# A change to a kernel

A Trainium2 kernel in raw Bass. Each change is traced through the code before it is run; then its result is given, and at the end why.

## The inputs

From the reference program:

~~~python
D_MODEL = 2048
BATCH = 1
SEQ = 256
DEPTH = 1
CHUNK = 64
Q_BLOCK = 128
HEAD_DIM = 128
SB_HEADS = 8
DN_HEADS = 8
SB_WIDTH = SB_HEADS * HEAD_DIM
DN_WIDTH = DN_HEADS * HEAD_DIM
MIX_WIDTH = SB_WIDTH + DN_WIDTH
SHORT_CONV = 4
FFN_CONV = 3
D_FF = 5632
IN_COLS = 3 * SB_WIDTH + 4 * DN_WIDTH + 2 * DN_HEADS
EPS = 1e-6
kernel_name = "sb_gdn_hybrid_convffn_block"
_drawn_inputs = setup_inputs
def setup_inputs(seed: int = 0) -> dict:
    key = jax.random.key(seed)
    ks = jax.random.split(key, 20)
    f32 = jnp.float32
    nrm = lambda k, shape, s: jax.random.normal(k, shape, f32) * s
    gain = lambda k, shape: 1.0 + 0.05 * jax.random.normal(k, shape, f32)
    dt = jnp.exp(jax.random.uniform(ks[5], (DEPTH, DN_HEADS), f32, math.log(1e-3), math.log(1e-1)))
    return {
        "x": jax.random.normal(ks[0], (BATCH, SEQ, D_MODEL), f32),
        "w_in": nrm(ks[1], (DEPTH, D_MODEL, IN_COLS), D_MODEL ** -0.5),
        "sb_out_gain": gain(ks[2], (DEPTH, HEAD_DIM)),
        "dn_conv_w": nrm(ks[3], (DEPTH, SHORT_CONV, 3 * DN_WIDTH), SHORT_CONV ** -0.5),
        "dn_a_log": jnp.log(jax.random.uniform(ks[4], (DEPTH, DN_HEADS), f32, 1.0, 16.0)),
        "dn_dt_bias": dt + jnp.log(-jnp.expm1(-dt)),
        "dn_out_gain": gain(ks[6], (DEPTH, HEAD_DIM)),
        "w_out": nrm(ks[7], (DEPTH, MIX_WIDTH, D_MODEL), MIX_WIDTH ** -0.5),
        "ln_mix_pre": gain(ks[8], (DEPTH, D_MODEL)),
        "ln_mix_post": gain(ks[9], (DEPTH, D_MODEL)),
        "w_up": nrm(ks[10], (DEPTH, D_MODEL, 2 * D_FF), D_MODEL ** -0.5),
        "ffn_conv_w": nrm(ks[11], (DEPTH, FFN_CONV, 2 * D_FF), FFN_CONV ** -0.5),
        "ffn_conv_b": nrm(ks[12], (DEPTH, 2 * D_FF), 0.01),
        "w_down": nrm(ks[13], (DEPTH, D_FF, D_MODEL), D_FF ** -0.5),
        "ln_ffn_pre": gain(ks[14], (DEPTH, D_MODEL)),
        "ln_ffn_post": gain(ks[15], (DEPTH, D_MODEL)),
    }
def setup_inputs(seed=0):
    import zlib
    import numpy as np
    out = dict(_drawn_inputs(seed))
    spreads = {}
    factors = {'dn_out_gain': 2.669, 'ffn_conv_b': 7.09}
    for name, (base, spread) in spreads.items():
        noise = np.random.default_rng([zlib.crc32(name.encode()), seed]).standard_normal(out[name].shape)
        drawn = base * np.exp(spread * noise) if base else spread * noise
        out[name] = __import__('jax').numpy.asarray(drawn.astype(out[name].dtype))
    for name, factor in factors.items():
        out[name] = (out[name] * factor).astype(out[name].dtype)
    return out
~~~

## The kernel

This version passes the check below. Parts that the changes do not touch are left out, as marked.

~~~python
from contextlib import ExitStack
import numpy as np
import concourse.bass as bass
from concourse import mybir
P = 128
T = 256
D = 2048
KT = D // P
DFF = 5632
FT = DFF // P
HEADS = 8
NJ = T // P
EPS = 1e-6
QSCALE = float(P) ** -0.5
GROUP = 4
CHUNK_K = 4
CHUNK = 2048
RAW = 4
# ... lines 19 to 25 stand in the diff
BH = HEADS // BATCHES
FEAT_GROUPS = 10
IN_GROUPS = 14
OUT_GROUPS = 4
SKIPPED = 4 * (IN_GROUPS - FEAT_GROUPS + OUT_GROUPS)
UP_STEPS = FT // GROUP
# ... lines 32 to 42 left out
ALL_UNITS = HEADS * NJ
GROUP_TILE = [8, 0, 16, 12, 4, 20, 32, 36, 40, 44]
CONV_GROUPS = 6
SILU_PLACE = [28, 44, 58, 76, 92, 115]
CONV_AT = [(3, 5, 7, 10)] + [(1, 3, 5, 7)] * 2 + [(1, 4, 7, 10)] * 2 + [(1, 3, 5, 8)]
def token_banks(g):
# ... lines 49 to 55 stand in the diff
        PLACE["kk", _b, _g] = _l + 2 + _g
        PLACE["low", _b, _g] = _l + 4 + _g
        PLACE["qk", _b, _g] = _l + 13 + _g
        PLACE["qa", _b, _g] = _l + 14 + _g
        PLACE["qt", _b, _g] = _l + 17 + _g
# ... lines 61 to 70 left out
        PLACE[_name, _b] = _l + _n
# ... lines 72 to 86 left out
def hybrid_block_kernel(nc, x, x_tok, wts, w_ba, post_gains, head_gains, dn_conv, dn_gate, ffn_cw, ffn_cb,
# ... lines 88 to 93 left out
    with ctx:
        def sb(name, shape, dt=f32):
            return ctx.enter_context(nc.sbuf_tensor(name, shape, dt))
        def sem(name):
            return ctx.enter_context(nc.semaphore(name))
        half = sb("half", [P, 4, T])
        ident = sb("ident", [P, P])
        ones = sb("ones", [P, P])
        ssq = sb("ssq", [P, 2, NJ, NB])
        stat = sb("stat", [P, 4, NJ])
        part_sum = sb("part_sum", [P, 2, NJ])
        dcw = sb("dcw", [P, 4, 24])
# ... lines 106 to 112 stand in the diff
        x_in = sb("x_in", [P, GAINS + KT * T])
        gains = x_in[:, 0:GAINS].rearrange("p (a k) -> p a k", k=KT)
        xfeat = x_in[:, GAINS:GAINS + KT * T].rearrange("p (k t) -> p k t", t=T)
        res = x_in[:, GAINS:GAINS + KT * T].rearrange("p (j d) -> p j d", j=NJ)
        raw = sb("raw", [P, RAW, CHUNK])
        w_hi = sb("w_hi", [P, RING, PIECE], f32r)
        w_lo = sb("w_lo", [P, RING, PIECE], f32r)
        halfs = [half[:, i, :] for i in range(4)]
        base = (nc.sbuf_base + 63) // 64 * 64
        xhl = nc.alloc_sbuf_tensor_at("xhl", [P, KT, 2, T], f32r, offset=base)
# ... lines 123 to 147 left out
        neg1 = checker[:, 1, :]
        dm1_first = cut(BH * P).rearrange("p (i n) -> p i n", n=P)
        pos_block = cut(P)
        terms = cut(UNITS * BASE).rearrange("p (u i) -> p u i", i=BASE)
        base_cols = cut(UNITS * BASE).rearrange("p (u i) -> p u i", i=BASE)
# ... lines 153 to 158 stand in the diff
        bb = cut(2 * 4 * P).rearrange("p (b u n) -> p b u n", b=2, n=P)
        block_l = arena[:, b0:b0 + BASE * BH * BASE].rearrange("p (j u i) -> p j u i", j=BASE, i=BASE)
        osb = cut(UNITS * P).rearrange("p (u n) -> p u n", n=P)
        otok = [osb, bb.rearrange("p b u n -> p (b u) n")]
        dm1 = [dm1_first, bb[:, 0, :, :]]
        ba_both = squares.rearrange("p u n -> p (u n)")[0:32, 0:T]
        grow = cut(P)[0:ALL_UNITS, :]
        hgains = cut(2 * P).rearrange("p (a n) -> p a n", n=P)
# ... lines 167 to 172 left out
        xcopy = arena[:, a0 + T:a0 + T + NJ * D].rearrange("p (j d) -> p j d", j=NJ)
        wba = arena[:, 48 * T:48 * T + KT * 16].rearrange("p (k n) -> p k n", n=16)
# ... lines 175 to 191 left out
        ps = [ctx.enter_context(nc.psum_tensor(f"bank{i}", [P, 512], f32)) for i in range(8)]
        raw_full = [sem(f"raw_full{i}") for i in range(RAW)]
        hi_ready = sem("hi_ready")
        lo_ready = sem("lo_ready")
        piece_used = sem("piece_used")
        half_ready = sem("half_ready")
        bank_free = sem("bank_free")
        out_done = sem("out_done")
        T_ = dict()
        def s(name):
            if name not in T_:
                T_[name] = sem(name)
            return T_[name]
# ... lines 205 to 209 left out
        SO_TOK = [spb[:, i, 768:1024] for i in range(4)]
        ZB = [ps[4], ps[5], ps[6], ps[7]]
# ... lines 212 to 229 left out
        def gate_rows_of(b):
            return col[:, GCUM, block_n(b)].rearrange("p (u o) -> p u o", o=1).to_broadcast([P, UNITS, P])
        def last_gate_rows(b):
            return col[:, GCUM, block_n(b)].rearrange("p (i j o) -> p i j o", j=NJ, o=1)[:, :, 1, :].to_broadcast([P, BH, P])
        block = ctx.enter_context(nc.Block())
        NX = 4
# ... lines 236 to 255 stand in the diff
            sp.dma_start(res, x_tok).then_inc(s("x_tok_in"), 16)
            follow(PLACE["grow"])
            sp.wait_ge(s("grow_sb"), 1)
            sp.dma_start(gate_rows, grow).then_inc(s("gate_rows_in"), 16)
            sp.wait_ge(s("gate_rows_in"), 16)
            sp.dma_start(dm.rearrange("p h t -> p (h t)"),
                         gate_rows.rearrange("(a n) t -> a (n t)", a=1).to_broadcast([P, HEADS * T])
                         ).then_inc(s("dm_in"), 16)
            for b in range(BATCHES):
                follow(PLACE["store", b] + 1)
                sp.wait_ge(s("low_ready"), 2 * b + 2)
                for i in range(NBLK):
                    rows_ = slice(i * BASE, (i + 1) * BASE)
                    sp.dma_start(scratch[b].rearrange("p (u i) -> p u i", i=BASE)[rows_], ltri[rows_, 0:BH, rows_]
                                 ).then_inc(s("scratch_in"), 16)
                follow(PLACE["store", b] + 5)
                sp.wait_ge(s("scratch_in"), 16 * NBLK * (b + 1))
                for jh in range(2):
                    rows_ = slice(jh * BASE // 2, (jh + 1) * BASE // 2)
                    sp.dma_start(block_l[:, rows_].rearrange("p j u i -> p (j u i)"),
                                 scratch[b].rearrange("(n j) (o x) -> n o j x", j=BASE, o=1)[:, :, rows_, :].rearrange(
                                     "n o j x -> n o (j x)").to_broadcast([NBLK, BASE, BASE * BH * BASE // 2])
                                 ).then_inc(s(f"block_in{jh}"), 16)
            follow(16 * IN_GROUPS)
            with sp.Fori(IN_CHUNKS // RAW, CHUNKS // RAW) as i:
                for slot in range(RAW):
                    sp.wait_ge(lo_ready, i * (4 * RAW) + 4 * (slot + 1 - RAW))
                    sp.dma_start(raw[:, slot, :], wts[bass.ds(i * RAW + slot, 1), :, :].rearrange("a p n -> p (a n)")
                                 ).then_inc(raw_full[slot], 16)
            for j in range(NJ):
                for c in range(NB):
                    sp.wait_ge(s("y_ready"), NB * j + c + 1)
                    sp.dma_start(out[:, j, c * 512:(c + 1) * 512], res[:, j, c * 512:(c + 1) * 512]
                                 ).then_inc(out_done, 16)
            sp.wait_ge(out_done, 16 * NJ * NB)
        @block.gpsimd
        def _(pool):
            n = [0]
            def step(ins):
                n[0] += 1
# ... lines 296 to 301 stand in the diff
            step(pool.memset(triu[:, :], 1.0))
            pool.affine_select(out=triu[:, :], in_=triu[:, :], compare_op=ALU.is_ge, fill=0.0, base=0,
                               pattern=[[1, P]], channel_multiplier=-1).then_inc(s("const_ready"), 1)
            step(pool.memset(pos_block[:, :], 1.0))
# ... lines 306 to 311 left out
            for lv in range(LEVELS):
                w = BASE << lv
                na = P // (2 * w)
                for side in range(2):
# ... lines 316 to 319 left out
                    last = pool.affine_select(out=m, in_=m, compare_op=ALU.is_ge, fill=0.0, base=first + w - 1,
# ... lines 321 to 323 left out
            last.then_inc(s("checker_ready"), 1)
            at = [-1]
            def follow(place):
                while at[0] < place:
                    at[0] += 1
                    g, j = divmod(at[0] - 13, 16)
                    if j < GROUP and 0 <= g < FEAT_GROUPS:
                        n_ = 4 * g + j
                        pool.wait_ge(bank_free, n_ + 5)
                        if n_ == 0:
                            pool.wait_ge(s("x_scale"), 1)
                        tile = proj[:, GROUP_TILE[g] + j, :]
                        query = 1 if 32 <= GROUP_TILE[g] < 40 else 0
                        pool.tensor_tensor(tile, tile, token_scale[:, query, :], ALU.mult).then_inc(s("scaled"), 1)
# ... lines 338 to 353 left out
            def z_gain(b):
                for j in range(NJ):
                    pool.wait_ge(s("tok_evac"), 4 + 2 * b + j + 1)
                    v = ztok[:, j, 512 * b:512 * b + 512].rearrange("p (a c) -> p a c", c=P)
                    pool.tensor_tensor(v, v, each(hgains[:, 1, :]), ALU.mult).then_inc(s("z_gain"), 1)
# ... lines 359 to 390 left out
            def up_scale(g):
                for q in range(GROUP):
                    pool.wait_ge(bank_free, g * 4 + (q + 5 - SKIPPED))
                    tile = fhist[:, q, 2:2 + T]
                    pool.tensor_tensor(tile, tile, token_scale[:, 0, :], ALU.mult).then_inc(s("up_scaled"), 1)
            def act_lo(i):
                for q in range(GROUP):
                    pool.wait_ge(s("act_hi"), i * 4 + (q + 1))
                    k = slice(i * 4 + q, i * 4 + q + 1) if isinstance(i, int) else bass.ds(i * 4 + q, 1)
# ... lines 400 to 406 left out
                up_scale(i * 2 + (UG + 2))
            up_scale(UG + 2 * UP_STEPS - 1)
            act_lo(UP_STEPS - 1)
        @block.scalar
# ... lines 411 to 419 stand in the diff
                                     ).then_inc(hi_ready, 1)
            def halves(n, j, b, used):
                act_e.wait_ge(piece_used, used)
                act_e.wait_ge(bank_free, n + 1)
                nc.scalar.activation(halfs[j % 4], ps[b][:, T:2 * T], ACT.Copy).then_inc(half_ready, 1)
            def group_halves(g, j, skipped):
                halves(g * 4 + (j - skipped), j, j, g * 16 + (RING + 12 + j + 1))
# ... lines 427 to 432 left out
            def token_evac(g):
                n_ = g - FEAT_GROUPS
                for j in range(NJ):
                    if j == 0:
                        act_e.wait_ge(s("tok_mm"), n_ + 1)
                    else:
                        act_e.wait_ge(piece_used, RING + 16 * (g + 1))
                    dst, func = (vtok, ACT.Copy) if n_ < 2 else (ztok, ACT.Silu)
                    nc.scalar.activation(dst[:, j, 512 * (n_ % 2):512 * (n_ % 2) + 512], ps[token_banks(g)[j]][:, :], func,
                                         scale=stat[:, 3, j:j + 1]).then_inc(s("tok_evac"), 1)
            at = [-1]
            def follow(place):
                while at[0] < place:
                    at[0] += 1
                    p = at[0]
                    g, r = divmod(p, 16)
                    if p < 16 * IN_GROUPS:
                        split(g, AHEAD + r)
                    if (p - 13) % 16 < GROUP and 13 <= p < 16 * FEAT_GROUPS + 1:
                        group_halves((p - 13) // 16, (p - 13) % 16, 0)
                    if 1 <= g <= CONV_GROUPS:
                        if r + 1 in CONV_AT[g - 1]:
                            conv_first(g - 1, CONV_AT[g - 1].index(r + 1))
                    if p in SILU_PLACE:
                        c = SILU_PLACE.index(p)
                        t0 = GROUP_TILE[c]
                        act_e.wait_ge(s("conv_done"), 4 * c + 4)
                        nc.scalar.activation(proj[:, t0:t0 + 4, :], conv[:, :, :], ACT.Silu).then_inc(s("silu_done"), 1)
                    if r == 0 and g > FEAT_GROUPS:
                        token_evac(g - 1)
            def conv_first(c, j):
                t = GROUP_TILE[c] + j
                act_e.wait_ge(s("scaled"), 4 * c + j + 1)
                if c:
                    act_e.wait_ge(s("silu_done"), c)
                else:
                    act_e.wait_ge(s("small_in"), 32)
# ... lines 470 to 493 stand in the diff
            act_e.dma_start(fcw[:, :, :], ffn_cw).then_inc(s("ffn_in"), 16)
            act_e.dma_start(fcb[:, :], ffn_cb).then_inc(s("ffn_in"), 16)
            act_e.wait_ge(s("wba_in"), 16)
# ... lines 497 to 507 stand in the diff
            nc.scalar.activation(stat[:, 3, :], stat[:, 3, :], ACT.Sqrt).then_inc(s("row_root"), 1)
            n = [0]
            def step(ins):
                n[0] += 1
                ins.then_inc(s("act_step"), 1)
                act_e.wait_ge(s("act_step"), n[0])
            follow(PLACE["ba_turn"] + 2)
            act_e.wait_ge(s("ba_sb"), 1)
            act_e.wait_ge(s("gate_in"), 16)
            nc.scalar.activation(gate[:, 2, :], gate[:, 0, :], ACT.Exp).then_inc(s("gate_act"), 1)
            nc.scalar.activation(col[:, BETA, :], col[:, B_RAW, :], ACT.Exp, scale=-1.0).then_inc(s("gate_act"), 1)
            step(nc.scalar.activation(col[:, E_A, :], col[:, A_RAW, :], ACT.Abs))
            step(nc.scalar.activation(col[:, E_A, :], col[:, E_A, :], ACT.Exp, scale=-1.0))
            nc.scalar.activation(col[:, LN_A, :], col[:, E_A, :], ACT.Ln, bias=1.0).then_inc(s("gate_act"), 1)
            follow(PLACE["gcum"] + 1)
# ... lines 523 to 525 left out
            def decay(b):
# ... lines 527 to 530 left out
                nc.scalar.activation(dm1[b], dm1[b], ACT.Exp, scale=-1.0).then_inc(s("dexp"), 1)
# ... lines 532 to 536 left out
            for b in range(BATCHES):
                h0 = BH * b
                for g in range(2):
# ... lines 540 to 544 left out
                    for r in range(0, 4, 2):
                        u = 4 * g + r
                        nc.scalar.activation(kd[:, u // 2, :], ps[4 + g][:, r * P:(r + 1) * P], ACT.Copy,
                                             scale=c_(KE, 8 * b + u))
# ... lines 549 to 591 left out
                nc.scalar.activation(state, ps[5][:, :], ACT.Copy).then_inc(s("s_sb"), 1)
# ... lines 593 to 604 left out
                nc.scalar.activation(v_new[1], ps[5][:, :], ACT.Copy).then_inc(s("v1_sb"), 1)
# ... lines 606 to 612 left out
            def sb_exp(h):
# ... lines 614 to 617 left out
                nc.scalar.activation(SP[h % BH], SP[h % BH], ACT.Exp, scale=-1.0).then_inc(s("sb_e"), 1)
# ... lines 619 to 632 left out
            def sb_hi(h):
                follow(PLACE["ot", h] + 1)
                act_e.wait_ge(s("ot_mm"), h + 1)
                nc.scalar.activation(mix[:, 4 + h, 0, :], ZB[h % BH][:, T:2 * T], ACT.Copy).then_inc(s("sb_hi"), 1)
            def z_hi(b, g):
                act_e.wait_ge(s("zturn_mm"), 2 * b + g + 1)
                slot = (12 if b else 0) + 2 * g
                nc.scalar.activation(mix[:, slot:slot + 2, 0, :],
                                     ps[2 * b + g].rearrange("p (i t) -> p i t", t=T), ACT.Copy).then_inc(s("z_hi"), 1)
# ... lines 642 to 667 left out
            def out_squares(c, tokens):
                for j in tokens:
                    if j == 0:
                        act_e.wait_ge(s("tok_mm"), IN_GROUPS - FEAT_GROUPS + c + 1)
                    else:
                        act_e.wait_ge(piece_used, RING + 16 * (IN_GROUPS + c + 1))
# ... lines 674 to 680 left out
            def first_hi(j):
                for i in range(2):
                    act_e.wait_ge(s("ht_mm" if j else "first_mm"), i + 1)
                    for kk in range(2):
                        k = 2 * i + kk
                        nc.scalar.activation(xhl[:, k, 0, j * P:(j + 1) * P],
                                             ps[4 + i][:, (2 * kk + j) * P:(2 * kk + j + 1) * P], ACT.Copy,
                                             scale=gains[:, 1, k:k + 1]).then_inc(s("hn_hi" if j else "first_hi"), 1)
# ... lines 689 to 708 left out
            def hidden_hi(c):
                for i in range(2):
                    act_e.wait_ge(s("ht_mm"), 2 * c + i + 1)
                    for kk in range(2):
                        k = 4 * c + 2 * i + kk
                        nc.scalar.activation(xhl[:, k, 0, :], ps[4 + 2 * (c % 2) + i][:, kk * T:(kk + 1) * T], ACT.Copy,
                                             scale=gains[:, 1, k:k + 1]).then_inc(s("hn_hi"), 1)
# ... lines 716 to 722 left out
            act_e.wait_ge(s("h_ready"), NJ * NB)
            act_e.wait_ge(s("m_sq"), NJ * NB)
            for j in range(NJ):
                nc.scalar.activation(hsq[:, j, :], res[:, j, :], ACT.Square, accum_out=stat[:, 1, j:j + 1]).then_inc(s("h_sq"), 1)
            slots(UG, 9, 13)
            act_e.wait_ge(s("row_inv"), 2)
            nc.scalar.activation(stat[:, 1, :], stat[:, 1, :], ACT.Sqrt).then_inc(s("row_root"), 1)
# ... lines 730 to 736 left out
            def act_hi(i, q):
                act_e.wait_ge(s("prod_ready"), i * 4 + (q + 5))
                nc.scalar.activation(act[:, bass.ds(i * 4 + q, 1), 0, :].rearrange("p a t -> p (a t)"),
                                     prod[:, q % 2, :], ACT.Copy).then_inc(s("act_hi"), 1)
# ... lines 741 to 759 left out
            def down_squares(c, tokens):
                for j in tokens:
                    if j == 0:
                        act_e.wait_ge(s("tok_mm"), IN_GROUPS - FEAT_GROUPS + OUT_GROUPS + c + 1)
                    else:
                        act_e.wait_ge(piece_used, RING + 4 * DC + FT * (c + 1))
# ... lines 766 to 774 left out
            act_e.wait_ge(piece_used, RING + 4 * DC)
# ... lines 776 to 783 left out
            for j in range(NJ):
# ... lines 785 to 787 left out
                nc.scalar.activation(stat[:, 2, j:j + 1], ssq[:, 1, j, NB - 1:NB], ACT.Sqrt, scale=1.0 / D,
                                     bias=part_sum[:, 1, j:j + 1]).then_inc(s("row_root"), 1)
        @block.vector
        def _(dve):
# ... lines 792 to 797 left out
            def split(g, i):
                slot, quarter = (i // 4) % RAW, i % 4
                dve.wait_ge(hi_ready, g * 16 + (i + 1))
                V.tensor_tensor(w_lo[:, i % RING, :], raw[:, slot, quarter * PIECE:(quarter + 1) * PIECE],
                                w_hi[:, i % RING, :].bitcast(f32), ALU.subtract).then_inc(lo_ready, 1)
            def added(n_, j, b, out_):
                dve.wait_ge(half_ready, n_ + 1)
# ... lines 805 to 810 stand in the diff
                t = GROUP_TILE[c] + j
                dve.wait_ge(s("conv_first"), n_ + 1)
                for lag in range(1, 4):
                    if lag > 1:
                        dve.wait_ge(s("conv_step"), 2 * n_ + lag - 1)
                    V.scalar_tensor_tensor(conv[:, j, lag:T], proj[:, t, 0:T - lag], dcw[:, 3 - lag, t:t + 1],
                                           conv[:, j, lag:T], ALU.mult, ALU.add
                                           ).then_inc(s("conv_done") if lag == 3 else s("conv_step"), 1)
            def follow(place):
                while at[0] < place:
                    at[0] += 1
                    p = at[0]
                    g, r = divmod(p, 16)
                    if p < 16 * IN_GROUPS:
                        split(g, AHEAD + r)
                    if (p - 13) % 16 < GROUP and 13 <= p < 16 * FEAT_GROUPS + 1:
                        g_, j = divmod(p - 13, 16)
                        added(4 * g_ + j, j, j, proj[:, GROUP_TILE[g_] + j, :])
                    if 1 <= g <= CONV_GROUPS and r in CONV_AT[g - 1]:
                        conv_tile(g - 1, CONV_AT[g - 1].index(r))
            def input_lo(q, part=range(4)):
                for k in (4 * q + kk for kk in part):
# ... lines 833 to 840 stand in the diff
            split(0, 5)
            input_lo(2)
            follow(2)
            for half_ in range(2):
                input_lo(3, range(2 * half_, 2 * half_ + 2))
# ... lines 846 to 848 left out
            V.tensor_tensor(wba_hl[:, :, 1, :], wba[:, :, :], wba_hl[:, :, 0, :].bitcast(f32), ALU.subtract
# ... lines 850 to 854 left out
            dve.wait_ge(s("x_sq"), NJ)
            step(V.tensor_scalar(stat[:, 3, :], stat[:, 3, :], 1.0 / D, EPS, ALU.mult, ALU.add))
            V.reciprocal(stat[:, 3, :], stat[:, 3, :]).then_inc(s("row_inv"), 1)
            follow(12)
# ... lines 859 to 865 stand in the diff
            follow(PLACE["scale"])
            dve.wait_ge(s("x_sum"), 1)
            V.tensor_copy(token_scale[:, 0, :], ps[4][:, 0:T])
            V.tensor_scalar(token_scale[:, 1, :], ps[4][:, 0:T], QSCALE, None, ALU.mult).then_inc(s("x_scale"), 1)
            follow(PLACE["ba_turn"] + 1)
            dve.wait_ge(s("gate_in"), 16)
            dve.wait_ge(s("ba_turn"), 1)
            logit = col[:, B_RAW:B_RAW + 2, :].rearrange("p x (h j) -> p (x h) j", j=NJ)
            part = col[:, E_A:E_A + 2, :].rearrange("p x (h j) -> p (x h) j", j=NJ)
            for j in range(NJ):
                step(V.tensor_scalar(part[:, :, j], ps[6][:, 64 * j + 16:64 * j + 32], stat[:, 3, j:j + 1], None, ALU.mult))
            for j in range(NJ):
                step(V.scalar_tensor_tensor(logit[:, :, j], ps[6][:, 64 * j:64 * j + 16], stat[:, 3, j:j + 1],
                                            part[:, :, j], ALU.mult, ALU.add))
            def per_head(v):
                return v.rearrange("p (h o) -> p h o", o=1).to_broadcast([P, HEADS, NJ])
            def by_head(name):
                return col[:, name, :].rearrange("p (h j) -> p h j", j=NJ)
            V.tensor_tensor(by_head(A_RAW), by_head(A_RAW), per_head(gate[:, 1, :]), ALU.add).then_inc(s("ba_sb"), 1)
            follow(PLACE["gate"])
# ... lines 886 to 898 left out
            V.tensor_copy(grow, ps[6][0:ALL_UNITS, 2 * P:3 * P]).then_inc(s("grow_sb"), 1)
# ... lines 900 to 907 left out
            for b in range(BATCHES):
# ... lines 909 to 916 left out
                V.tensor_scalar(col[:, CNEG, bn], col[:, CPOS, bn], -1.0, None, ALU.mult).then_inc(s("k_norm"), 1)
# ... lines 918 to 940 left out
                for i in range(1, BASE):
# ... lines 942 to 944 left out
                    if i == 6:
                        dve.wait_ge(s("k_root"), b + 1)
                        V.tensor_tensor(col[:, KC, bn], col[:, KN, bn], col[:, CPOS, bn], ALU.mult).then_inc(s("k_scale"), 1)
# ... lines 948 to 969 left out
                for lv in range(LEVELS):
# ... lines 971 to 973 left out
                    V.tensor_tensor(xb, ps[4].rearrange("p (u n) -> p u n", n=P),
                                    checker[:, lv:lv + 1, :].to_broadcast([P, BH, P]), ALU.mult).then_inc(s("x_sb"), 1)
# ... lines 976 to 1035 left out
            for r in range(BATCHES):
# ... lines 1037 to 1045 left out
                dve.wait_ge(s("small_in"), 32)
# ... lines 1047 to 1073 left out
            def residual(src, row, j, a_, b_, ready):
                v, r_ = src[:, j, a_:b_], res[:, j, a_:b_]
                V.scalar_tensor_tensor(r_, v, stat[:, row, j:j + 1], r_, ALU.mult, ALU.add).then_inc(s(ready), 1)
            def hidden(j, c):
                residual(mixo, 0, j, c * 512, (c + 1) * 512, "h_ready")
            def partial_sum(a, squares_, done):
                dve.wait_ge(s(squares_), NJ * (NB - 1))
                step(V.tensor_reduce(part_sum[:, a, :], ssq[:, a, :, 0:NB - 1], mybir.AxisListType.X, ALU.add))
                V.tensor_scalar(part_sum[:, a, :], part_sum[:, a, :], 1.0 / D, EPS, ALU.mult, ALU.add).then_inc(s(done), 1)
# ... lines 1083 to 1150 left out
            for j in range(NJ):
                V.tensor_scalar(diag[:, j, :], ident[:, :], stat[:, 1, j:j + 1], None, ALU.mult).then_inc(s("h_diag"), 1)
# ... lines 1153 to 1161 left out
            def ffn_conv(i, part, q):
# ... lines 1163 to 1167 left out
                dve.wait_ge(s("up_scaled"), i * 8 + (4 * part + q + 1))
                col = bass.ds(i * 4 + (part * FT + q), 1)
                for k in range(3):
# ... lines 1171 to 1173 left out
                    else:
                        dve.wait_ge(s("fconv_step"), i * 24 + (12 * part + 3 * q + k))
# ... lines 1176 to 1197 left out
            V.memset(mark[:, 0:1], 0.0).then_inc(s("gelu_done"), 2)
            V.memset(mark[:, 1:2], 0.0).then_inc(s("prod_ready"), 4)
            V.memset(mark[:, 2:3], 0.0).then_inc(s("act_lo"), 2)
# ... lines 1201 to 1220 left out
            for j in range(NJ):
# ... lines 1222 to 1226 left out
                V.reciprocal(stat[:, 2, j:j + 1], stat[:, 2, j:j + 1]).then_inc(s("y_inv"), 1)
# ... lines 1228 to 1236 left out
        def _(pe):
            M = nc.tensor.matmul
            def tile_piece(g, r, skipped, operand=None):
                q, j = divmod(r, GROUP)
                pe.wait_ge(lo_ready, g * 16 + (r + 1))
                if q == 0:
                    pe.wait_ge(bank_free, g * 4 + (j + 1 - skipped))
                def high(kk):
                    k = CHUNK_K * q + kk
                    return M(ps[j][:, :], w_hi[:, r % RING, kk * P:(kk + 1) * P], xhl[:, k, :, :].rearrange("p a t -> p (a t)"),
                             start=(k == 0), stop=(k == KT - 1), skip_group_check=True)
                def low(kk):
                    return M(ps[j][:, 0:T], w_lo[:, r % RING, kk * P:(kk + 1) * P], xhl[:, CHUNK_K * q + kk, 0, :],
                             start=False, stop=False, skip_group_check=True)
                for kk in range(0, CHUNK_K, 2):
                    if operand is not None:
                        operand(kk)
                    high(kk)
                    low(kk)
                    low(kk + 1)
                    last = high(kk + 1)
                last.then_inc(piece_used, 1)
            def group(g):
                for r in range(16):
                    tile_piece(g, r, SKIPPED)
            def token_piece(p, hl, banks, first, last_, second_tile=None):
                pe.wait_ge(lo_ready, p + 1)
                for j in range(NJ):
                    bank, t = ps[banks[j]], slice(j * P, (j + 1) * P)
                    if j and second_tile is not None:
                        second_tile()
                    M(bank[:, :], hl[:, 0, t], w_hi[:, p % RING, :], start=first, stop=False, skip_group_check=True)
                    M(bank[:, :], hl[:, 0, t], w_lo[:, p % RING, :], start=False, stop=False, skip_group_check=True)
                    ins = M(bank[:, :], hl[:, 1, t], w_hi[:, p % RING, :], start=False, stop=last_,
                            skip_group_check=True)
# ... lines 1272 to 1297 stand in the diff
                    if g < FEAT_GROUPS:
                        tile_piece(g, r, 0)
                        continue
                    if r == 0 and g < FEAT_GROUPS + 2:
                        pe.wait_ge(bank_free, 4 * FEAT_GROUPS + 2 + 2 * (g - FEAT_GROUPS))
                    elif r == 0:
# ... lines 1304 to 1311 stand in the diff
                pe.wait_ge(s("wba_lo"), 1)
                for k in range(4 * q, 4 * q + 4):
                    last = M(ps[5][0:32, :], wba_hl[:, k, :, :].rearrange("p a n -> p (a n)"),
                             xhl[:, k, :, :].rearrange("p a t -> p (a t)"), start=(k == 0), stop=(k == KT - 1),
                             skip_group_check=True)
            last.then_inc(s("ba_mm"), 1)
            follow(PLACE["stat"])
            pe.wait_ge(s("const_ready"), 1)
            pe.wait_ge(s("x_diag"), NJ)
            M(ps[4][:, 0:T], ones[:, :], xdiag.rearrange("p j c -> p (j c)"), start=True, stop=True).then_inc(s("x_sum"), 1)
            follow(PLACE["ba_turn"])
            pe.wait_ge(s("ba_sum"), 1)
            pe.wait_ge(s("const_ready"), 2)
            for j in range(NJ):
                last = nc.tensor.transpose(ps[6][:, 64 * j:64 * j + 32], ba_both[:, j * P:(j + 1) * P], ident[0:32, 0:32])
            last.then_inc(s("ba_turn"), 1)
            follow(PLACE["gcum"])
            pe.wait_ge(s("const_ready"), 3)
            pe.wait_ge(s("g_col"), 1)
            M(ps[6][:, 0:16], triu[:, :], col[:, GATE, :], start=True, stop=True)
            M(ps[6][:, 16:32], ones[:, :], col[:, GATE, :], start=True, stop=True).then_inc(s("gcum_mm"), 1)
# ... lines 1333 to 1336 left out
            def turn(src, bank, done):
                for r in range(4):
                    last = nc.tensor.transpose(bank[:, r * P:(r + 1) * P], src(r), ident[:, :])
                last.then_inc(s(done), 1)
            def x_mm(b, lv):
                follow(PLACE["x", b, lv])
                pe.wait_ge(s("f_ready"), (LEVELS + 1) * b + lv + 1)
                for i in range(BH):
                    last = M(ps[4][:, i * P:(i + 1) * P], ltri[:, i, :], both_halves(turned_at, i, lv),
                             start=True, stop=True)
                last.then_inc(s("x_mm"), 1)
            def y_mm(b, lv):
# ... lines 1349 to 1351 left out
                for i in range(BH):
                    last = M(ps[6][:, i * P:(i + 1) * P], xb[:, i, :], both_halves(grown_at, i, lv), start=True, stop=True)
                last.then_inc(s("y_mm"), 1)
            def each_head(bank, lhs, rhs, done):
                for i in range(BH):
                    last = M(bank[:, i * P:(i + 1) * P], lhs(i), rhs(i), start=True, stop=True)
                last.then_inc(s(done), 1)
            for b in range(BATCHES):
# ... lines 1360 to 1371 left out
                for g in range(2):
# ... lines 1373 to 1377 left out
                    for r in range(4):
                        k_ = chunk(1, 4 * g + r)
                        last = M(ps[6 + g][:, r * P:(r + 1) * P], k_, k_, start=True, stop=True)
                    last.then_inc(s("a_mm"), 1)
                for g in range(2):
# ... lines 1383 to 1385 left out
                    for r in range(4):
                        u = 4 * g + r
                        last = M(ps[4 + g][:, r * P:(r + 1) * P], chunk(1, u), chunk(0, u), start=True, stop=True)
                    last.then_inc(s("qk_mm"), 1)
# ... lines 1390 to 1401 left out
                def part(v):
# ... lines 1403 to 1420 left out
            def sb_z(h):
# ... lines 1422 to 1426 left out
                M(zb[:, T:T + P], proj[:, 40 + h, P:T], proj[:, 32 + h, P:T], start=False, stop=True,
                  skip_group_check=True).then_inc(s("z_mm"), 1)
# ... lines 1429 to 1436 left out
            def sb_av(h):
# ... lines 1438 to 1443 left out
                M(zb[:, P:T], at_[:, T:T + P], vtok[:, 1, hs], start=False, stop=True).then_inc(s("av_mm"), 1)
            def sb_ot(h):
                follow(PLACE["ot", h])
                pe.wait_ge(s("so_tok"), h + 1)
                for j in range(NJ):
                    js = slice(j * P, (j + 1) * P)
                    last = nc.tensor.transpose(ZB[h % BH][:, T + j * P:T + (j + 1) * P], SO_TOK[h % BH][:, js], ident[:, :])
                last.then_inc(s("ot_mm"), 1)
# ... lines 1452 to 1478 left out
            def by_token_tile(pieces, banks, between=None):
                for j in range(NJ):
                    bank, t = ps[banks[j]], slice(j * P, (j + 1) * P)
                    for i, (p, hl) in enumerate(pieces):
                        last_ = i == len(pieces) - 1
                        if j == 0:
                            pe.wait_ge(lo_ready, p + 1)
                        M(bank[:, :], hl[:, 0, t], w_hi[:, p % RING, :], start=False, stop=False, skip_group_check=True)
                        M(bank[:, :], hl[:, 0, t], w_lo[:, p % RING, :], start=False, stop=False, skip_group_check=True)
                        ins = M(bank[:, :], hl[:, 1, t], w_hi[:, p % RING, :], start=False, stop=last_,
                                skip_group_check=True)
                        if j and i == 4 and between is not None:
                            between()
                        if j:
                            ins.then_inc(piece_used, 1)
# ... lines 1494 to 1512 left out
            def hidden_t(c, i, tokens):
                for kk in range(2):
                    for j in tokens:
                        k = 4 * c + 2 * i + kk
                        last = nc.tensor.transpose(ps[4 + 2 * (c % 2) + i][:, (2 * kk + j) * P:(2 * kk + j + 1) * P],
                                                   res[:, j, k * P:(k + 1) * P], ident[:, :])
                return last
            def hidden_tiles(c):
                pe.wait_ge(s("h_ready"), HIDDEN_AT[c])
                if c >= 2:
                    pe.wait_ge(s("hn_lo"), 4 * (c - 1))
                for i in range(2):
                    if c < 2:
                        pe.wait_ge(s("m_evac"), 2 * c + 6)
                    hidden_t(c, i, range(NJ)).then_inc(s("ht_mm"), 1)
            def first_turn():
                pe.wait_ge(s("m_evac"), 6)
# ... lines 1530 to 1536 stand in the diff
                both = ps[r].rearrange("p (a t) -> p a t", a=2)[:, :, t]
                def high(k):
                    return M(both, w_hi[:, r % RING, k * P:(k + 1) * P], xhl[:, k, :, t], start=(j == 0 and k == 0),
                             stop=False, skip_group_check=True)
                def low(k):
# ... lines 1542 to 1547 stand in the diff
                    low(k + 1)
                    last = high(k + 1)
                if j:
# ... lines 1551 to 1562 stand in the diff
                    hidden_tiles(1)
            def hidden_operand(r):
                return lambda kk: pe.wait_ge(s("hn_lo"), r + kk + 2)
            for r in range(GROUP, 16):
                tile_piece(UG, r, SKIPPED, hidden_operand(r) if r % 4 == 0 else None)
# ... lines 1568 to 1570 left out
            M(ps[4][:, 0:T], ones[:, :], diag.rearrange("p j c -> p (j c)"), start=True, stop=True
# ... lines 1572 to 1577 left out
            for c in range(NB):
                if c == 2:
                    pe.wait_ge(bank_free, DC + 4 - SKIPPED)
                for k in range(FT if c < NB - 1 else FT - RING):
# ... lines 1582 to 1587 left out
def weight_chunks(w_in, w_out, w_up, w_down):
# ... lines 1589 to 1596 left out
    sb, dn = w_in[:, :3 * HEADS * P], w_in[:, 3 * HEADS * P:]
# ... lines 1598 to 1608 left out
def kernel(**inputs):
# ... lines 1610 to 1617 left out
    w_ba = w_in[:, proj_cols:].reshape(KT, P, 16).transpose(1, 0, 2)
# ... lines 1619 to 1644 left out
~~~

## The check

Each version is built for the chip and then run in the instruction-level simulator with its race detector on. The run must end, and the outputs must be finite and agree with the reference within bounds. A version can fail by a data race, a semaphore race, a deadlock, NaN or inf, wrong values, a read of memory that it has not written, or a refusal by the build. The simulator fills memory that was never written with NaN and refuses most reads of bytes that still belong to an earlier tile. The race detector takes semaphore waits and drains, with what follows from them, as order. Queue order serves between TensorE's matmuls and transposes, except in the row-tile case below; on another engine it does not order a compute instruction's write after an earlier compute instruction's read, whatever the distance. It also counts as data races, when nothing orders them, two engines on one PSUM bank and 32-partition quadrant, reads included; two matmuls from different row tiles of one tiling mode into one bank and quadrant; and two Pool instructions in which different Q7 cores both read or both write the same 16 partitions, the cores being counted from each operand's start partition. A wait on an engine's compute instruction covers its earlier compute instructions. Most reads of SBUF or PSUM bytes last written under another tensor's name are refused, padding included.

## Change 1, to the kernel above

~~~diff
--- before.py
+++ after.py
@@ -19,7 +19,7 @@
 PIECE = CHUNK // 4
 RING = 8
 AHEAD = 6
-FIRST_WARM = 4
+FP32_PIECES = 2
 GAINS = 2 * KT
 HIDDEN_AT = [3, 4, 6, 8]
 BATCHES = 2
@@ -49,7 +49,7 @@
     return (2 * (g % 2), 2 * (g % 2) + 1)
 def down_bank(c, j):
     return (4 + 2 * c + j) % 8
-PLACE = {"ba": 10, "stat": 15, "ba_turn": 17, "scale": 16, "gate": 20, "gcum": 25, "grow": 28}
+PLACE = {"ba": 11, "stat": 15, "ba_turn": 17, "scale": 16, "gate": 20, "gcum": 25, "grow": 28}
 for _b, _l in enumerate((37, 104)):
     for _g in range(2):
         PLACE["kt", _b, _g] = _l + _g
@@ -106,7 +106,7 @@
         fcw = sb("fcw", [P, 3, 2 * FT])
         fcb = sb("fcb", [P, 2 * FT])
         gate = sb("gate", [P, 3, HEADS])
-        mark = sb("mark", [P, 4])
+        mark = sb("mark", [P, 6])
         token_scale = sb("token_scale", [P, 2, T])
         line = 512
         pad = sb("pad", [P, (-nc.sbuf_base - 4 * GAINS) % line // 4])
@@ -153,6 +153,7 @@
         block_row = cut(BASE)
         triu = cut(P)
         kd = cut(BH * P).rearrange("p (i n) -> p i n", n=P)
+        zero = kd[:, 0, :]
         b0 = used[0]
         squares = cut(UNITS * P).rearrange("p (u n) -> p u n", n=P)
         xb = squares[:, 0:BH, :]
@@ -236,20 +237,31 @@
         @block.sync
         def _(sp):
             for q in range(NX):
-                a_, b_ = (GAINS + 4 * T * q if q else 0), GAINS + 4 * T * (q + 1)
-                sp.dma_start(x_in[:, a_:b_], x[:, a_:b_]).then_inc(s(f"x_in{q}"), 16)
+                a_, b_ = GAINS + 4 * T * q, GAINS + 4 * T * (q + 1)
                 if q == 0:
-                    sp.dma_start(raw[:, 0, 0:2 * PIECE], wts[0, :, 0:2 * PIECE]).then_inc(s("first_w"), 16)
+                    m_ = GAINS + 2 * T
+                    sp.dma_start(x_in[:, 0:m_], x[:, 0:m_]).then_inc(s("x_first"), 16)
+                    sp.dma_start(raw[:, 0, 0:PIECE], wts[0, :, 0:PIECE]).then_inc(s("first_w0"), 16)
+                    sp.dma_start(x_in[:, m_:b_], x[:, m_:b_]).then_inc(s("x_in0"), 16)
+                    sp.dma_start(raw[:, 0, PIECE:2 * PIECE], wts[0, :, PIECE:2 * PIECE]).then_inc(s("first_w1"), 16)
                     sp.dma_start(raw[:, 0, 2 * PIECE:CHUNK], wts[0, :, 2 * PIECE:CHUNK]).then_inc(raw_full[0], 16)
                     continue
+                sp.dma_start(x_in[:, a_:b_], x[:, a_:b_]).then_inc(s(f"x_in{q}"), 16)
+                if q == 1:
+                    sp.dma_start(raw[:, 1, 0:2 * PIECE], wts[1, :, 0:2 * PIECE]).then_inc(s("second_w"), 16)
+                    sp.dma_start(raw[:, 1, 2 * PIECE:CHUNK], wts[1, :, 2 * PIECE:CHUNK]).then_inc(raw_full[1], 16)
+                    continue
                 sp.dma_start(raw[:, q, :], wts[q, :, :]).then_inc(raw_full[q], 16)
-            sp.dma_start(xcopy, x_tok).then_inc(s("x_copy_in"), 16)
+            for j in range(NJ):
+                sp.dma_start(xcopy[:, j, :], x_tok[:, j, :]).then_inc(s(f"x_copy{j}"), 16)
             at = [NX]
             def follow(place):
                 while at[0] < min((place + 8) // 4 + RAW - 1, IN_CHUNKS):
                     c = at[0]
                     at[0] += 1
                     sp.wait_ge(lo_ready, 4 * (c + 1 - RAW))
+                    if c == RAW:
+                        sp.wait_ge(piece_used, RING + FP32_PIECES)
                     sp.dma_start(raw[:, c % RAW, :], wts[c, :, :]).then_inc(raw_full[c % RAW], 16)
             follow(24)
             sp.wait_ge(s("xn_lo"), KT)
@@ -296,6 +308,7 @@
                 ins.then_inc(s("pool_step"), 1)
                 pool.wait_ge(s("pool_step"), n[0])
             pool.memset(ones[:, :], 1.0).then_inc(s("const_ready"), 1)
+            pool.memset(zero, 0.0).then_inc(s("zero_ready"), 1)
             step(pool.memset(ident[:, :], 0.0))
             pool.affine_select(out=ident[:, :], in_=ident[:, :], compare_op=ALU.not_equal, fill=1.0, base=0,
                                pattern=[[-1, P]], channel_multiplier=1).then_inc(s("const_ready"), 1)
@@ -411,9 +424,9 @@
         def _(act_e):
             def split(g, i):
                 slot, quarter = (i // 4) % RAW, i % 4
-                if isinstance(g, int) and g == 0 and i == 0:
-                    act_e.wait_ge(s("first_w"), 16)
-                elif quarter == 0 or isinstance(g, int) and g == 0 and i == 2:
+                if isinstance(g, int) and g == 0 and i == 4:
+                    act_e.wait_ge(s("second_w"), 16)
+                elif quarter == 0 or isinstance(g, int) and g == 0 and i in (2, 6):
                     act_e.wait_ge(raw_full[slot], (g + i // 16) * 16 + 16)
                 act_e.wait_ge(piece_used, g * 16 + (i + 1))
                 nc.scalar.activation(w_hi[:, i % RING, :], raw[:, slot, quarter * PIECE:(quarter + 1) * PIECE], ACT.Copy
@@ -470,24 +483,27 @@
                 nc.scalar.activation(conv[:, j, :], proj[:, t, :], ACT.Copy, scale=dcw[:, 3, t:t + 1]
                                      ).then_inc(s("conv_first"), 1)
             def input_hi(q, part=range(4)):
-                act_e.wait_ge(s(f"x_in{q}"), 16)
+                act_e.wait_ge(s("x_first" if q == 0 and part[0] == 0 else f"x_in{q}"), 16)
                 for k in (4 * q + kk for kk in part):
                     nc.scalar.activation(xhl[:, k, 0, :], xfeat[:, k, :], ACT.Copy, scale=gains[:, 0, k:k + 1]
                                          ).then_inc(s("xn_hi"), 1)
             act_e.wait_ge(s("const_ready"), 1)
             nc.scalar.activation(mark[:, 2:3], ones[:, 0:1], ACT.Copy)
-            input_hi(0)
-            for i in range(4):
+            for k in (0, 2):
+                act_e.wait_ge(s("x_in0" if k else "x_first"), 16)
+                nc.scalar.activation(halfs[k], xfeat[:, k, :], ACT.Copy, scale=gains[:, 0, k:k + 1]).then_inc(s("x_even"), 1)
+                input_hi(0, range(k, k + 2))
+            for i in range(FP32_PIECES, 4):
                 split(0, i)
-            act_e.dma_start(wba[:, :, :], w_ba).then_inc(s("wba_in"), 16)
-            act_e.dma_start(dcw[:, :, :], dn_conv).then_inc(s("small_in"), 16)
-            act_e.dma_start(gate[:, 0:2, :], dn_gate).then_inc(s("gate_in"), 16)
-            act_e.dma_start(hgains[:, :, :], head_gains).then_inc(s("small_in"), 16)
             input_hi(1)
             split(0, 4)
             split(0, 5)
+            act_e.dma_start(wba[:, :, :], w_ba).then_inc(s("wba_in"), 16)
+            act_e.dma_start(dcw[:, :, :], dn_conv).then_inc(s("small_in"), 16)
             input_hi(2)
             follow(2)
+            act_e.dma_start(gate[:, 0:2, :], dn_gate).then_inc(s("gate_in"), 16)
+            act_e.dma_start(hgains[:, :, :], head_gains).then_inc(s("small_in"), 16)
             for half_ in range(2):
                 input_hi(3, range(2 * half_, 2 * half_ + 2))
                 follow(3 + half_)
@@ -497,11 +513,11 @@
             nc.scalar.activation(wba_hl[:, :, 0, :], wba[:, :, :], ACT.Copy).then_inc(s("wba_hi"), 1)
             follow(7)
             nc.scalar.activation(mark[:, 3:4], ones[:, 0:1], ACT.Sqrt)
-            act_e.wait_ge(s("x_copy_in"), 16)
+            follow(9)
             for j in range(NJ):
+                act_e.wait_ge(s(f"x_copy{j}"), 16)
                 if j:
                     act_e.wait_ge(s("x_sq"), j)
-                follow(7 + 2 * j)
                 nc.scalar.activation(xsq, xcopy[:, j, :], ACT.Square, accum_out=stat[:, 3, j:j + 1]).then_inc(s("x_sq"), 1)
             follow(11)
             act_e.wait_ge(s("row_inv"), 1)
@@ -805,6 +821,8 @@
                 return V.tensor_tensor(out_, ps[b][:, 0:T], halfs[j % 4], ALU.add).then_inc(bank_free, 1)
             V.memset(mark[:, 0:1], 0.0).then_inc(bank_free, 4)
             V.memset(mark[:, 1:2], 0.0).then_inc(piece_used, RING)
+            V.memset(mark[:, 4:5], 0.0).then_inc(hi_ready, FP32_PIECES)
+            V.memset(mark[:, 5:6], 0.0).then_inc(lo_ready, FP32_PIECES)
             at = [-1]
             def conv_tile(c, j):
                 n_ = 4 * c + j
@@ -833,8 +851,11 @@
                     dve.wait_ge(s("xn_hi"), k + 1)
                     V.scalar_tensor_tensor(xhl[:, k, 1, :], xfeat[:, k, :], gains[:, 0, k:k + 1],
                                            xhl[:, k, 0, :].bitcast(f32), ALU.mult, ALU.subtract).then_inc(s("xn_lo"), 1)
-            input_lo(0)
-            for i in range(4):
+            for k in (1, 3):
+                dve.wait_ge(s("x_first" if k == 1 else "x_in0"), 16)
+                V.tensor_scalar(halfs[k], xfeat[:, k, :], gains[:, 0, k:k + 1], None, ALU.mult).then_inc(s("x_odd"), 1)
+                input_lo(0, range(k - 1, k + 1))
+            for i in range(FP32_PIECES, 4):
                 split(0, i)
             input_lo(1)
             split(0, 4)
@@ -859,7 +880,7 @@
             dve.wait_ge(s("row_root"), 1)
             for j in range(NJ):
                 V.tensor_scalar(xdiag[:, j, :], ident[:, :], stat[:, 3, j:j + 1], None, ALU.mult).then_inc(s("x_diag"), 1)
-            follow(14)
+            follow(15)
             dve.wait_ge(s("ba_mm"), 1)
             step(V.tensor_copy(ba_both, ps[5][0:32, 0:T]))
             V.tensor_tensor(ba_both[0:16, :], ba_both[0:16, :], ps[5][0:16, T:2 * T], ALU.add).then_inc(s("ba_sum"), 1)
@@ -1272,26 +1293,23 @@
                     if last_ and j == 0:
                         ins.then_inc(s("tok_mm"), 1)
                 ins.then_inc(piece_used, 1)
-            def first_piece():
-                pe.wait_ge(hi_ready, 1)
-                pe.wait_ge(bank_free, 1)
-                for kk in range(0, CHUNK_K, 2):
-                    pe.wait_ge(s("xn_lo"), kk + 2)
-                    for k in (kk, kk + 1):
-                        M(ps[0][:, :], w_hi[:, 0, k * P:(k + 1) * P], xhl[:, k, :, :].rearrange("p a t -> p (a t)"),
-                          start=(k == 0), stop=False, skip_group_check=True)
-                    pe.wait_ge(lo_ready, 1)
-                    for k in (kk, kk + 1):
-                        last = M(ps[0][:, 0:T], w_lo[:, 0, k * P:(k + 1) * P], xhl[:, k, 0, :],
-                                 start=False, stop=False, skip_group_check=True)
+            def fp32_piece(r):
+                pe.wait_ge(s(f"first_w{r}"), 16)
+                for k in range(CHUNK_K):
+                    pe.wait_ge(s("x_odd" if k % 2 else "x_even"), k // 2 + 1)
+                    last = M(ps[r][:, 0:T], raw[:, 0, r * PIECE + k * P:r * PIECE + (k + 1) * P], halfs[k],
+                             start=False, stop=False, skip_group_check=True)
                 last.then_inc(piece_used, 1)
             at = [0]
             def follow(place):
                 while at[0] < min(place, 16 * IN_GROUPS):
                     g, r = divmod(at[0], 16)
                     at[0] += 1
-                    if g == 0 and r == 0:
-                        first_piece()
+                    if g == 0 and r < FP32_PIECES:
+                        fp32_piece(r)
+                        continue
+                    if g == 0 and r < GROUP:
+                        tile_piece(0, r, 0, lambda kk: pe.wait_ge(s("xn_lo"), kk + 2))
                         continue
                     if g == 0 and r % 4 == 0:
                         pe.wait_ge(s("xn_lo"), r + 4)
@@ -1304,8 +1322,11 @@
                         pe.wait_ge(s("tok_evac"), 2 * (g - FEAT_GROUPS - 1))
                     token_piece(16 * g + r, xhl[:, r, :, :], token_banks(g), r == 0, r == KT - 1)
             pe.wait_ge(s("const_ready"), 1)
-            for _ in range(FIRST_WARM):
-                M(ps[7][:, :], ones[:, :], ones.rearrange("p (a c) -> p a c", a=1).to_broadcast([P, 4, P]), start=True, stop=True)
+            pe.wait_ge(s("zero_ready"), 1)
+            pe.wait_ge(bank_free, FP32_PIECES)
+            for r in range(FP32_PIECES):
+                M(ps[r][:, :], ones[:, :], zero.rearrange("p (a c) -> p a c", a=1).to_broadcast([P, 4, P]),
+                  start=True, stop=False, skip_group_check=True)
             for q in range(4):
                 follow(PLACE["ba"] + q)
                 pe.wait_ge(s("xn_lo"), 4 * q + 4)
@@ -1530,7 +1551,7 @@
                 pe.wait_ge(s("h_ready"), 1)
                 for i in range(2):
                     hidden_t(0, i, (0,)).then_inc(s("first_mm"), 1)
-            def first_piece(r, j):
+            def first_piece(r, j, between=None):
                 t = slice(j * P, (j + 1) * P)
                 pe.wait_ge(lo_ready, UG * 16 + (r + 1))
                 pe.wait_ge(bank_free, UG * 4 + (r + 1 - SKIPPED))
@@ -1542,6 +1563,8 @@
                     return M(ps[r][:, t], w_lo[:, r % RING, k * P:(k + 1) * P], xhl[:, k, 0, t], start=False, stop=False,
                              skip_group_check=True)
                 for k in range(0, CHUNK_K, 2):
+                    if k and between is not None:
+                        between()
                     pe.wait_ge(s("hn_lo" if j else "first_lo"), k + 2)
                     high(k)
                     low(k)
@@ -1551,12 +1574,12 @@
                     last.then_inc(piece_used, 1)
             by_token_tile([(16 * (IN_GROUPS + NB - 1) + k, mix[:, k, :, :]) for k in range(KT - RING, KT)],
                           (2 * NB - 2, 2 * NB - 1), first_turn)
+            def second_turn():
+                pe.wait_ge(s("h_ready"), 3)
+                for i in range(2):
+                    hidden_t(0, i, (1,)).then_inc(s("ht_mm"), 1)
             for r in range(GROUP):
-                first_piece(r, 0)
-                if r == 2:
-                    pe.wait_ge(s("h_ready"), 3)
-                    for i in range(2):
-                        hidden_t(0, i, (1,)).then_inc(s("ht_mm"), 1)
+                first_piece(r, 0, second_turn if r == 2 else None)
             for r in range(GROUP):
                 first_piece(r, 1)
                 if r == 0:
~~~

### Trace

1. Inventory, in diff order.
- Constants: `FIRST_WARM` goes and `FP32_PIECES = 2` comes. `PLACE["ba"]` goes 10→11.
- Buffers: `mark` grows 4→6 columns. `zero = kd[:, 0, :]`, an alias.
- SP: chunk 0 arrives as `first_w0`, `first_w1`, `raw_full[0]`; x block 0 as `x_first`, `x_in0`; chunk 1 as `second_w`, `raw_full[1]`; xcopy as `x_copy0/1`. Chunk 4 gains a wait `piece_used >= 10`.
- Pool: memset of `zero`, `zero_ready`.
- ACT: split waits change; `halfs[0]`, `halfs[2]` are written with `x_even`; splits 0 and 1 go; small DMAs and follows move.
- DVE: presets `hi_ready` +2 and `lo_ready` +2; `halfs[1]`, `halfs[3]` with `x_odd`; `follow(14)`→`follow(15)`.
- PE: `fp32_piece` replaces the input `first_piece`. Zero matmuls go into banks 0 and 1. The second hidden turn moves inside piece 2.

2. SP loads. `m_ = GAINS + 2*T`, so `x_first` covers the gains and k=0,1, and `x_in0` covers k=2,3. ACT uses `x_first` for `halfs[0]` and `input_hi(0, range(0,2))`. For part[0]=2 it waits `x_in0`. DVE k=1 waits `x_first`, and k=3 waits `x_in0`. The `input_lo` pair (0,1) reads k=0 after `xn_hi`, and k=2 comes after `x_in0`. All x reads are covered.

3. Weights. Split i=2 has quarter 2 and waits `raw_full[0] >= 16`, the DMA of 2*PIECE:CHUNK; i=3 follows it. Split i=4 waits `second_w`, and i=5 lies in the same half. Split i=6 waits `raw_full[1] >= 16`. PE pieces 0 and 1 read `raw[:, 0, r*PIECE...]` after `first_w{r}`. Chunk 4 overwrites slot 0: SP waits `lo_ready >= 4`, which is 2 preset plus splits 2 and 3, and `piece_used >= 10`, which is 8 plus PE's two pieces. Piece 2 cannot replace one of these because PE completes in order. Split i=16 waits `raw_full[0] >= 32`, i.e. 16+16. Slot reuse is closed.

4. PSUM accumulation. The zero matmul has `start=True` over 512 columns of banks 0 and 1, so data is 0 and every bit is set. As the Trainium skill's PSUM page states, later writes without `first_mm` add where bits are set. fp32 pieces add to columns 0:256. Piece 4 (q=1, j=0) has k=4, so `start=(k == 0)` is false and it adds on both halves. Columns T:2T lack only the w_hi*x_lo term of k 0..3, and the fp32 product already includes that. Banks 2 and 3 start at k=0 in pieces 2 and 3. Values hold. Operands `raw` and `halfs` are both f32 in SBUF, and output is 256 columns: legal.

5. `zero` bytes. Pool memsets them and PE waits `zero_ready >= 1` and `const_ready >= 1`. Could the xcopy DMA overlay kd? `a0` is left out; nothing printed shows an overlap. kd is cut right after `triu`, which Pool also writes at start. The later kd write by ACT lies far behind PE work. No fault can be rested on this.

6. `halfs`. PE waits for k=0..3: `x_even>=1`, `x_odd>=1`, `x_even>=2`, `x_odd>=2`. Each semaphore has one writer engine. The next write, `halves(0, ...)`, waits `piece_used >= 21`, past both fp32 pieces. DVE's writes are covered through PE's `x_odd` waits.

7. `piece_used`. DVE gives 8. PE now increments without needing `hi_ready`: could it count before DVE's preset? Piece 0 waits `x_odd >= 1`, a DVE instruction after the presets, and a wait on an engine's compute instruction covers its earlier ones. ACT's first wait is `>= 3`; it is met by the 8. Split i=8 needs 9, i.e. PE piece 0. Ordered.

8. `lo_ready`: both preset and splits come from DVE, in order. PE piece 2 waits 3, i.e. 2+split 2. Fine.

9. `hi_ready`: DVE presets 2, ACT adds 1 per split from i=2. DVE's split i=2 waits 3. Is ACT's increment ordered after the preset? ACT waits `piece_used >= 3`, which covers the `mark[:, 1:2]` memset, while the `hi_ready` preset is the next DVE instruction. So the two increments are unordered with each other. Could splits 2, 3 and 4 reach 3 with the preset pending? The only printed waiter is DVE itself, behind the preset and behind two `tensor_scalar` and four `input_lo` instructions in a strict FIFO engine. A sequencer wait is not a completion claim, though, so queue order alone does not prove the increment landed. Even in that case the wait would imply split 2 is done. This stays as the open risk; no printed line gives an explicit DVE self-wait.

10. Removed `first_piece` waits: `hi_ready 1`, `bank_free 1`, `xn_lo`, `lo_ready 1`. PE now waits `bank_free >= 2`, met by 4. Pieces 2 and 3 take `lo_ready` in `tile_piece` and `xn_lo >= kk+2` by the operand callback: kk=0 gives 2, kk=2 gives 4, matching `high(kk+1)`. Piece 4 waits `xn_lo >= 8`.

11. Deadlock around ba. PE runs pieces 0..13, then `ba_mm`. DVE `follow(15)` includes p=15, which needs `half_ready >= 3`, hence `piece_used >= 23`, PE piece 14. PE issues it in `follow(PLACE["stat"])` before blocking on `x_diag`, and `x_diag` precedes `follow(15)` on DVE. DVE split 21 needs ACT with `piece_used >= 22`, piece 13. PE then runs pieces 15 and 16; the latter needs `bank_free >= 5`, `added(0)` at p=13. ACT passes `row_inv`, produced before `follow(12)`. No cycle.

12. ACT `follow(9)` before the squares needs `piece_used >= 16`, PE piece 7; that needs `lo_ready >= 8`. The DVE follow before `x_sq` is left out in part, but its lookahead is 6, and the printed `follow(2)` already reaches split 8. Each square waits its own `x_copy{j}`, and j=1 waits `x_sq >= 1` for reusing `xsq`.

13. Second turn. `between()` at k=2 of piece 2 writes banks 4 and 5 for token 1. Might ACT still read token 0 there in `first_hi(0)`? Pieces 0 and 1 already waited `first_lo >= 4`, behind those reads. `h_ready >= 3` was waited at nearly the same place before, and no j=0 piece gives `piece_used`, so no one hangs on it.

14. Small DMAs: `small_in` is still waited at 32, covering both; `gate_in` and `wba_in` keep their waits. `mark` columns 4 and 5 exist in [P, 6]. Growth of 8 bytes is absorbed before the computed `pad`.

15. Weighing. The data paths, counts, PSUM bits and waits close. The riskiest new memory access is PE's read of raw slot 0, closed by `sp.wait_ge(piece_used, RING + FP32_PIECES)`. The remaining doubt is the `hi_ready` preset, incremented by DVE unordered with ACT's increments; if anything fails, it would be a semaphore race there. Since its only visible waiter is the presetting engine, a pass is the likelier forecast.

Verdict before the run: it passes the check (chance of passing: 62 in 100).

### Result

The version failed with a semaphore race.

~~~text
SemaphoreRace: Activation (I-642) increments semaphore 104:hi_ready from 4 to 5 and is not ordered after DVE (I-2706)'s wait for it >= 3, which can be met by DVE (I-2691) (incremented it to 2) and also by this update: on hardware the wait may pass after either.
~~~

## Trying a fix

Step 9 named this risk: DVE (I-2691) presets `hi_ready` to 2 after the `piece_used` memset that Activation waits on. Without that preset, splits 2, 3 and 4 alone make 3, so Activation (I-642), split 4, can meet DVE (I-2706)'s wait. The preset must precede the `piece_used` memset.

~~~diff
--- before.py
+++ after.py
@@ -821,6 +821,6 @@
                 return V.tensor_tensor(out_, ps[b][:, 0:T], halfs[j % 4], ALU.add).then_inc(bank_free, 1)
             V.memset(mark[:, 0:1], 0.0).then_inc(bank_free, 4)
+            V.memset(mark[:, 4:5], 0.0).then_inc(hi_ready, FP32_PIECES)
             V.memset(mark[:, 1:2], 0.0).then_inc(piece_used, RING)
-            V.memset(mark[:, 4:5], 0.0).then_inc(hi_ready, FP32_PIECES)
             V.memset(mark[:, 5:6], 0.0).then_inc(lo_ready, FP32_PIECES)
             at = [-1]
~~~

Activation's first split waits `piece_used >= 3`, which the two early PE pieces cannot supply without DVE's 8. That wait now covers the `hi_ready` preset, so every split increment follows it. The `lo_ready` preset and splits share DVE, and PE still waits `x_odd` before counting. No total changes and no wait is added. A fault hidden behind this one, such as the unprinted placement of `kd` or a later bank hazard, is the main risk. Chance of passing: 85 in 100.

The patched version passed the check.

The run confirms that one swap is enough: the `piece_used` memset follows the `hi_ready` preset, so Activation's first split waits for both. No count changes, nothing of the change is given up, and no other printed preset needs mending. "The preset must precede" is too strong: a further Activation wait on a later DVE compute instruction would also do. The patched version was not run on a chip.

## Why change 1 failed

By the semaphore rule for counts, an increment that a wait did not count is safe after that wait, or after all the increments that it counted. Split 4's follows split 2's but not the preset. Before the change, Activation alone incremented `hi_ready` in the printed lines. On a chip bad data is unlikely (not run): split i's wait for i + 1, less the preset's 2, still needs i - 1 Activation increments.

The trace in hindsight. Step 9 found the place and kept it as "the open risk", but weighed it by the wrong facts: "The only printed waiter is DVE itself, behind the preset". It settled on split 2 being done, when a semaphore race asks whether different increments can meet the wait. Step 15 then let the waiter's own engine tip the forecast to a pass.

The printed waits decide it. Before split 8, ACT waits on no DVE instruction after the preset: `piece_used >= i + 1` up to 8 is met by the memset just before it. Split 8 needs 9, hence PE piece 0, which waits `x_odd`. Step 7 made exactly this ordering test for `piece_used`, and it holds there. In the patched version the same memset comes after the preset, so the first split's wait is enough.

Steps 7 and 8 are right: PE's `piece_used` increments follow `x_odd`, and `lo_ready` has one incrementing engine.

To carry over. When a preset is added to a semaphore that another engine increments, check each increment of the other engine that could stand in for the preset in a wait's count: it must be ordered after that wait, or after the preset and the other increments that the wait counts. A wait of the other engine for the preset, or for a later compute instruction of the presetting engine, before its first increment is enough; so is a preset put ahead of a compute instruction that it already waits for, or on that engine. That the waiter issued the preset itself, on a compute instruction such as this memset, or that every meeting count implies good data, does not by itself satisfy this checker.
